# A change to a kernel

A Trainium2 kernel in raw Bass. Each change is traced through the code before it is run; then its result is given, and at the end why.

## The inputs

From the reference program:

~~~python
D_MODEL = 1024
BATCH = 1
SEQ = 128
DEPTH = 1
DEC_BATCH = 1
DEC_SEQ = 512
PAST_LEN = 256
GRID_W = 64
CONV_WIDTH = 512
CONV_K = 3
NA_HEADS = 8
NA_HEAD_DIM = 64
NA_WIDTH = NA_HEADS * NA_HEAD_DIM
WIN_H = 8
WIN_W = 16
COL_BLOCK = 16
COL_BAND = 32
PEER_HEADS = 8
PEER_KEY_DIM = 256
N_KEYS = 128
N_EXPERTS = N_KEYS * N_KEYS
PEER_TOPK = 16
PEER_BLOCK = 128
LN_EPS = 1e-5
NEG_INF = -1e30
ALPHA = (2 * DEPTH) ** 0.25
BETA = (8 * DEPTH) ** -0.25
IN_COLS = 3 * CONV_WIDTH + 3 * NA_WIDTH + 2 * D_MODEL
IN_SPLITS = (CONV_WIDTH, 2 * CONV_WIDTH, 3 * CONV_WIDTH,
             3 * CONV_WIDTH + NA_WIDTH, 3 * CONV_WIDTH + 2 * NA_WIDTH,
             3 * CONV_WIDTH + 3 * NA_WIDTH, 3 * CONV_WIDTH + 3 * NA_WIDTH + D_MODEL)
kernel_name = "hybrid_flow_shortconv_natten_peer_step"
_drawn_inputs = setup_inputs
def setup_inputs(seed: int = 0) -> dict:
    key = jax.random.key(seed)
    ks = jax.random.split(key, 24)
    def nrm(k, shape, s):
        return jax.random.normal(k, shape, jnp.float32) * s
    cache_shape = (DEC_BATCH, DEPTH, PAST_LEN, NA_HEADS, NA_HEAD_DIM)
    return {
        'x_prompt': nrm(ks[0], (BATCH, SEQ, D_MODEL), 1.0),
        'x_sample': nrm(ks[1], (DEC_BATCH, DEC_SEQ, D_MODEL), 1.0),
        'cache_k': nrm(ks[2], cache_shape, 1.0),
        'cache_v': nrm(ks[3], cache_shape, 1.0),
        'c': nrm(ks[4], (DEC_BATCH, D_MODEL), 1.0),
        'c_ctx': nrm(ks[5], (D_MODEL,), 1.0),
        'w_ada': nrm(ks[6], (DEPTH, D_MODEL, 6 * D_MODEL), 0.5 * D_MODEL ** -0.5),
        'b_ada': nrm(ks[7], (DEPTH, 6 * D_MODEL), 0.02),
        'w_in': nrm(ks[8], (DEPTH, D_MODEL, IN_COLS), D_MODEL ** -0.5),
        'conv_w': nrm(ks[9], (DEPTH, CONV_K, CONV_WIDTH), CONV_K ** -0.5),
        'w_conv_out': nrm(ks[10], (DEPTH, CONV_WIDTH, D_MODEL), CONV_WIDTH ** -0.5),
        'w_na_out': nrm(ks[11], (DEPTH, NA_WIDTH, D_MODEL), NA_WIDTH ** -0.5),
        'rpb': nrm(ks[12], (DEPTH, NA_HEADS, 2 * WIN_H - 1, 2 * WIN_W - 1), 0.1),
        'w_o': nrm(ks[13], (DEPTH, D_MODEL, D_MODEL), BETA * D_MODEL ** -0.5),
        'ln1_g': 1.0 + nrm(ks[14], (DEPTH, D_MODEL), 0.02),
        'ln1_b': nrm(ks[15], (DEPTH, D_MODEL), 0.02),
        'w_query': nrm(ks[16], (DEPTH, D_MODEL, PEER_HEADS * PEER_KEY_DIM), D_MODEL ** -0.5),
        'sub_keys': nrm(ks[17], (DEPTH, PEER_HEADS, 2, N_KEYS, PEER_KEY_DIM // 2), (PEER_KEY_DIM // 2) ** -0.5),
        'expert_u': nrm(ks[18], (DEPTH, N_EXPERTS, D_MODEL), D_MODEL ** -0.5),
        'expert_v': nrm(ks[19], (DEPTH, N_EXPERTS, D_MODEL), BETA),
        'ln2_g': 1.0 + nrm(ks[20], (DEPTH, D_MODEL), 0.02),
        'ln2_b': nrm(ks[21], (DEPTH, D_MODEL), 0.02),
    }
def setup_inputs(seed=0):
    import zlib
    import numpy as np
    out = dict(_drawn_inputs(seed))
    spreads = {}
    factors = {'cache_k': 7.762, 'cache_v': 6.773, 'rpb': 64.0, 'ln2_g': 8.702, 'ln2_b': 8.108}
    for name, (base, spread) in spreads.items():
        noise = np.random.default_rng([zlib.crc32(name.encode()), seed]).standard_normal(out[name].shape)
        drawn = base * np.exp(spread * noise) if base else spread * noise
        out[name] = __import__('jax').numpy.asarray(drawn.astype(out[name].dtype))
    for name, factor in factors.items():
        out[name] = (out[name] * factor).astype(out[name].dtype)
    return out
~~~

## The kernel

This version passes the check below. Parts that the changes do not touch are left out, as marked.

~~~python
from contextlib import ExitStack
import numpy as np
import concourse.bass as bass
from concourse import mybir
ALU = mybir.AluOpType
ACT = mybir.ActivationFunctionType
AX = mybir.AxisListType.X
F32 = mybir.dt.float32
U32 = mybir.dt.uint32
P = 128
D = 1024
KD = D // P
CTX, LAT = 128, 512
NT = CTX + LAT
TILES = NT // P
SECTIONS = ((0, CTX), (CTX, LAT))
GRID_W, ROWS = 64, 8
PAST = 256
HEADS, HD = 8, 64
WIN_W, COL_BLOCK, COL_BAND = 16, 16, 32
WIDE = COL_BLOCK + COL_BAND
BLOCKS = GRID_W // COL_BLOCK
RPB_H, RPB_W = 15, 31
PEER_HEADS, TOPK, NKEYS = 8, 16, 128
# ... lines 25 to 30 left out
SCALE = HD ** -0.5
# ... lines 32 to 35 left out
HALF = 512
MERGE = ("gconv", "gna", "branch")
# ... lines 38 to 42 left out
TURN = {e: n for n, e in enumerate(ORDER)}
# ... lines 44 to 46 left out
DTOK = len(DENSE) * P
KEYHALF = NKEYS // 2
STREAM = 2 * NKEYS
RING = 4
BATCH = 8
BATCHES = DTOK // BATCH
BAND_START = [min(max(j * COL_BLOCK - WIN_W // 2, 0), GRID_W - COL_BAND) for j in range(BLOCKS)]
MASK_OF = [0, 1, 1, 2]
def window_mask():
    m = np.zeros((P, 3, COL_BAND), np.float32)
    for j in (0, 1, 3):
        for p in range(P):
            q = j * COL_BLOCK + p % COL_BLOCK
            start = min(max(q - WIN_W // 2, 0), GRID_W - WIN_W)
            cols = BAND_START[j] + np.arange(COL_BAND)
            m[p, MASK_OF[j], (cols < start) | (cols >= start + WIN_W)] = NEG
    return m.reshape(P, 3 * COL_BAND)
def weight_loads():
    loads = [("ada", g) for g in range(4)]
    for n, g in enumerate(PROJ):
        loads.append(("in", 0, g))
        loads += [("ada", a) for a in ADA_AFTER[n]]
    loads += [("ada", a) for a in LATE_ADA]
    for s in range(2):
# ... lines 71 to 75 left out
        if s == 0:
            loads += [("ada", a) for a in LAST_ADA]
        loads += [("query", s, g) for g in range(4)]
    return loads
PROJ = (0, 2, 1, 5, 3, 4)
ADA_AFTER = ((), (4,), (5,), (6,), (7,), ())
LATE_ADA, LAST_ADA = (8, 9), (10, 11)
PROJ_AT = tuple(range(6)) + tuple(6 + 4 * n for n in range(7))
PROJ_CTX, PROJ_ALL = 6, PROJ_AT[-1]
ADA_AT = {0: (), 1: (8, 9), 2: (), 3: (), 4: ()}
SUMS_AT = {0: (), 1: (), 2: (8, 9), 3: (), 4: ()}
def mod_adds(g):
    return g + 1 if g < 4 else g + 2 if g < 10 else g + 3
def units():
    out = [("ctx", b, 0, 0) for b in range(2)]
    out += [("lat", hp, j, par) for hp in range(HEADS // 2) for j in range(BLOCKS) for par in range(2)]
    return out
UNITS = units()
NU = len(UNITS)
def exps_upto(n):
    return 4 * (n + 1) if n < 2 else 8 + (n - 1)
def outputs_upto(n):
    return n + 1 if n < 2 else 2 + (n - 1) // 2
def out_block(n):
    return n if n < 2 else 2 + (n - 2) // 2
def backbone(nc, x_prompt, x_sample, xT, ck_T, cache_v, c_T, w_ada, b_ada, w_in, convw_T, w_branch,
# ... lines 102 to 104 left out
    mods_d = nc.dram_tensor("mods_d", (2, 6 * D), F32, kind="Internal").ap()
    x1_d = nc.dram_tensor("x1_d", (NT, D), F32, kind="Internal").ap()
    u2_d = nc.dram_tensor("u2_d", (NT, D), F32, kind="Internal").ap()
    def rows(prompt, sample, e):
        return prompt[0] if e == 0 else sample[0, (e - 1) * P:e * P, :]
    with ExitStack() as ctx:
        def sem(name):
            return ctx.enter_context(nc.semaphore(name))
        arena = ctx.enter_context(nc.sbuf_tensor("arena", [P, 53184], F32))
        psum = ctx.enter_context(nc.psum_tensor("psum", [P, 8 * HALF], F32))
        def bank(b, n=1):
            return psum[:, b * HALF:(b + n) * HALF]
        YS, YS_LATE = bank(6, 2), bank(0, 2)
        def at(off, *shape):
            n = int(np.prod(shape))
            v = arena[:, off:off + n]
            if len(shape) == 2:
                v = v.rearrange("p (a b) -> p a b", b=shape[1])
            if len(shape) == 3:
                v = v.rearrange("p (a b c) -> p a b c", b=shape[1], c=shape[2])
            return v
        W_AT = [4096 * i for i in range(WSLOTS)] + [31744]
        W, W_FLAT, W_PARTS = [[at(o, *shape) for o in W_AT] for shape in ((KD, HALF), (KD * HALF,), (4, KD * P))]
        UR = [at(12288 + 1024 * i, D) for i in range(GROUP)]
        UT = at(20480, KD, NT)
        Aq, Bk, Cy = at(25600, 4, NT), at(28160, 4, NT), at(30720, 4, NT)
        YNA = [at(33280, 4, CTX), at(33792, 4, LAT)]
        CT = [at(33792, 4, CTX), at(35840, 4, LAT)]
        VB = at(35840, 2 * BLOCKS, HALF)
        MODS = at(35840, 6 * D)[0:2, :]
        CK = at(39936, 4, PAST)
        CV = at(40960, 2, HALF)
        WB = at(41984, HEADS, ROWS, WIDE)
        SK = at(45056, 2 * PEER_HEADS, NKEYS)
        DIAG = [at(9728 + P * i, P) for i in range(3)]
# ... lines 140 to 146 stand in the diff
        SG = [at(35328, 2, CTX), at(44032, 2, LAT)]
        MT = [at(33792, KD, CTX), at(25600, KD, LAT)]
        QT = [[at(o + 4 * P * i, 4, P) for i in range(2)] for o in (34816, 25600)]
        H = at(25600, KEYHALF, DTOK)
        RINGS = [at(8192 + 1024 * i, D) for i in range(RING)]
        XR = [at(18432, D)] + [at(40960 + 1024 * (e % 2), D) for e in range(1, TILES)]
        U2 = [at(19456, D)] + [at(29696 + 1024 * (e % 2), D) for e in range(1, TILES)]
        CANDS = [at({0: 12288}.get(e, 41984), PEER_HEADS, CAND) for e in range(TILES)]
        EQ = [at({0: 14336, 1: 28672}.get(e, 45056), PEER_HEADS, CAND) for e in range(TILES)]
        LATE = {e: at(o, 4, HALF) for e, o in ((1, 26624), (3, 35840), (4, 37888), (2, 39936))}
# ... lines 157 to 162 left out
        HOT_I = [at(8192, BATCH, NKEYS), UT[:, :, 4 * P:5 * P]]
        SUMMANDS = UR + RINGS[1:]
        DIGITS = {e: [at(2 * P * d, HK), at(2 * P * d + P, HK)] for d, e in enumerate(DENSE)}
# ... lines 166 to 172 left out
        SW = keep(4, NKEYS)
        SILP = at(small[0], KD, QUAD)
        PARTS4 = [at(small[0] + KD * QUAD + HALF * i, HALF) for i in range(2)]
        LEFT = keep(HEADS, ROWS, COL_BAND)
# ... lines 177 to 179 left out
        RIGHT_LOW = at(small[0], HEADS // 2, ROWS, COL_BAND)
        SPREAD = {e: keep(3, P) for e in DENSE}
        EID, GATE, DOTS = EID + [keep(HK).bitcast(U32)], GATE + [keep(HK)], DOTS + [keep(HK)]
        DGATE = {e: at(4 * P + P * d, HK) for d, e in enumerate(DENSE)}
        FIRST = keep(GROUP)
        TURNED = at(small[0], HK).bitcast(U32)
        MODT, CONVW, MASK, IOTA = keep(16, 2), keep(4, 3), keep(3, COL_BAND), keep(NKEYS)
# ... lines 187 to 194 left out
        RIGHT_HIGH = [buf[:, :, 0:CTX] for buf in (Aq, Bk)]
        PICKS = EID[0].bitcast(F32)
        BY_PICK = [TURNED, EID[1].bitcast(F32)]
        UPPER_UT, UPPER_PARTS, PART = 32, 40, 3072
        PARTS_AT = 41984
# ... lines 200 to 207 left out
        def bias_of(h, j):
            if j == 0:
                own = LEFT[:, h, :, :]
            elif j < BLOCKS - 1:
                off = BAND_START[j] - j * COL_BLOCK + COL_BLOCK
                own = WB[:, h, :, off:off + COL_BAND]
            elif h < HEADS // 2:
                own = RIGHT_LOW[:, h, :, :]
            else:
                half, n = divmod(h - HEADS // 2, 2)
                return RIGHT_HIGH[half][:, 2 * n:2 * n + 2, :].rearrange("p a (r c) -> p a r c", c=COL_BAND)
            return own.rearrange("p (a r) c -> p a r c", a=2)
        w_land = [sem(f"w_land{i}") for i in range(WSLOTS + 1)]
        part_land = [[sem(f"{kind}_land{c}") for c in range(4)] for kind in MERGE]
        consts_in, x_in, bias_in, ctx_in = sem("consts_in"), sem("x_in"), sem("bias_in"), sem("ctx_in")
        bada_in, keys_in = sem("bada_in"), sem("keys_in")
        cond_in, ada_out, ada_summed = sem("cond_in"), sem("ada_out"), sem("ada_summed")
        silu_step, ada_done, mod_added, modt_done, modt_ready = (
            sem("silu_step"), sem("ada_done"), sem("mod_added"), sem("modt_done"), sem("modt_ready"))
        u_ready, mods_out = sem("u_ready"), sem("mods_out")
        proj_done, proj_out, conv_step = sem("proj_done"), sem("proj_out"), sem("conv_step")
        kt_done, kt_out, cache_out, band_in = sem("kt_done"), sem("kt_out"), sem("cache_out"), sem("band_in")
        sc_done, s_scaled, win_step, max_done, exp_done = (
            sem("sc_done"), sem("s_scaled"), sem("win_step"), sem("max_done"), sem("exp_done"))
        bias_masked, diag_done = sem("bias_masked"), sem("diag_done")
        recip_done, norm_done, pt_done, pt_out, pv_done, po_out = (
            sem("recip_done"), sem("norm_done"), sem("pt_done"), sem("pt_out"), sem("pv_done"), sem("po_out"))
# ... lines 235 to 260 left out
        slot_of, before, last, counts, landed = {}, {}, {}, [0] * (WSLOTS + 1), {}
        for n, key in enumerate(loads):
# ... lines 263 to 270 left out
        def freed_by(key):
            kind = key[0]
            if kind == "ada":
                return ada_done, key[1] + 1
            if kind == "in":
                return proj_done, PROJ_AT[6 * key[1] + PROJ.index(key[2]) + 1]
            if kind in MERGE:
                return merge_done if kind == "branch" else gates_done, 8 * key[1] + 4 * key[2] + 4
            if kind == "out":
# ... lines 280 to 284 left out
        def merge_weights(pe, kind, s, hf, c):
            if hf == 0:
                weights(pe, (kind, s, 0))
            else:
                pe.wait_ge(part_land[MERGE.index(kind)][c], 16 * (s + 1))
            return W_PARTS[slot_of[kind, s, 1]][:, c, :].rearrange("p (k n) -> p k n", n=P)
        def sum_bank(g):
            return bank((4 if g < LATE_ADA[0] else 6) + g % 2)
# ... lines 293 to 299 stand in the diff
        def load_x1(eng, e):
            eng.dma_start(X1B[e], x1_d[e * P:(e + 1) * P, :]).then_inc(x1_in[e], 16)
        def load_norm(eng, s):
            for dst, src in zip(PRM2[s], (mods_d[s:s + 1, 5 * D:6 * D], ln2_g[0:1, :], ln2_b[0:1, :])):
                eng.dma_start(dst, src.partition_broadcast(P)).then_inc(prm2_in, 16)
        def value_load_of(n):
            return NKEYS + n
        def sum_slot(q):
            return q % len(SUMMANDS) if q < ROUND * GATE_ROUNDS else q % GROUP
        def landings():
# ... lines 310 to 317 left out
            for kind, e, k, slot in fetched:
                counts[slot] += 16
                out[kind, e, k] = counts[slot]
# ... lines 321 to 323 left out
        block = ctx.enter_context(nc.Block())
        @block.sync
        def _(sp):
            sp.wait_ge(cond_in, 48)
            for key in loads:
                if key == ("gconv", 1, 0):
                    sp.wait_ge(proj_out, PROJ_AT[6 + 4])
                    sp.wait_ge(conv_step, 28)
                    for j in range(BLOCKS):
                        for i in range(ROWS):
                            p0 = (i % 2) * GRID_W + BAND_START[j]
                            sp.dma_start(VB[(i % 4) * COL_BAND:(i % 4 + 1) * COL_BAND, 2 * j + i // 4, :],
                                         V[1][p0:p0 + COL_BAND, i // 2, :]).then_inc(band_in, 16)
                if key == ("branch", 1, 0):
                    sp.wait_ge(po_out, outputs_upto(NU - 1))
                if slot_of[key] == 3:
                    sp.wait_ge(merge_done, 16)
                dst, done = W_FLAT[slot_of[key]], w_land[slot_of[key]]
                if key[0] in MERGE and key[2] == 1:
                    if key[0] == "gconv":
                        for c in range(4):
                            sp.wait_ge(gates_done, 8 * key[1] + c + 1)
                            part = slice(c * KD * P, (c + 1) * KD * P)
                            for i, block in ((0, 6), (1, 8)):
                                own = W_PARTS[slot_of[MERGE[i], key[1], 1]]
                                sp.dma_start(own[:, c, :], w_in[block + 1, :, part]).then_inc(part_land[i][c], 16)
                            sp.wait_ge(merge_done, 8 * key[1] + c + 1)
                            own = W_PARTS[slot_of["branch", key[1], 1]]
                            sp.dma_start(own[:, c, :], w_branch[1, :, part]).then_inc(part_land[2][c], 16)
# ... lines 353 to 355 left out
                kind = key[0]
                if kind == "ada":
                    sp.dma_start(dst, w_ada[key[1]]).then_inc(done, 16)
                elif kind == "in":
                    sp.dma_start(dst, w_in[key[2]]).then_inc(done, 16)
                elif kind == "gconv":
                    sp.dma_start(dst, w_in[6 + key[2]]).then_inc(done, 16)
                elif kind == "gna":
                    sp.dma_start(dst, w_in[8 + key[2]]).then_inc(done, 16)
                elif kind == "branch":
                    sp.dma_start(dst, w_branch[key[2]]).then_inc(done, 16)
                elif kind == "out":
                    sp.dma_start(dst, w_o[key[2]]).then_inc(done, 16)
                else:
                    sp.dma_start(dst, w_query[key[2]]).then_inc(done, 16)
# ... lines 371 to 377 left out
            for n in range(STREAM):
# ... lines 379 to 393 left out
                if n < NKEYS:
                    src = expert_uT[n]
                else:
                    src = expert_v[0, (n - NKEYS) * NKEYS:(n - NKEYS + 1) * NKEYS, :]
                sp.dma_start(RINGS[n % RING], src).then_inc(ring_in[n % RING], 16)
# ... lines 399 to 403 left out
        def _(pool):
# ... lines 405 to 409 left out
            pool.dma_start(MASK, mask_in.rearrange("p (a b) -> p a b", b=COL_BAND)).then_inc(consts_in, 16)
            pool.dma_start(IOTA, iota_in).then_inc(consts_in, 16)
            pool.wait_ge(proj_out, 4)
            pool.dma_start(new_v[0, 0].rearrange("t h d -> t (h d)"), V[0][:, 0, :]).then_inc(cache_out, 16)
            pool.dma_start(SK, sub_keys_T).then_inc(keys_in, 16)
            pool.dma_start(WB, bias_rows).then_inc(bias_in, 16)
            def mask_bias(out, h0, h1, j):
                off = BAND_START[j] - j * COL_BLOCK + COL_BLOCK
                mask = MASK[:, MASK_OF[j]:MASK_OF[j] + 1, :].unsqueeze(1).to_broadcast([P, h1 - h0, ROWS, COL_BAND])
                pool.tensor_tensor(out, WB[:, h0:h1, :, off:off + COL_BAND], mask, ALU.add).then_inc(bias_masked, 1)
            pool.wait_ge(kt_out, 1)
            pool.dma_start(new_k[0, 0].rearrange("t h d -> t (h d)"), KTOK).then_inc(cache_out, 16)
            pool.wait_ge(mod_added, mod_adds(9) + 1)
            pool.dma_start(mods_d[:, 0:5 * D], MODS[:, 0:5 * D]).then_inc(mods_out, 16)
            pool.wait_ge(mods_out, 16)
            for c in range(4):
                pool.dma_start(CK[:, c, :], ck_T[c * P:(c + 1) * P, :]).then_inc(ctx_in, 16)
# ... lines 427 to 431 left out
            def score_rows(e, lo, hi):
                for k in range(lo, hi, 4):
# ... lines 434 to 487 left out
            mask_bias(RIGHT_LOW, 0, HEADS // 2, BLOCKS - 1)
            pool.wait_ge(mod_added, mod_adds(11))
# ... lines 490 to 492 left out
            for t in range(2):
                pool.dma_start(CV[:, t, :], cache_v[0, 0, t * P:(t + 1) * P].rearrange("t h d -> t (h d)")
                               ).then_inc(ctx_in, 16)
            pool.wait_ge(conv_step, 14)
            pool.wait_ge(kt_done, 1)
            pool.wait_ge(sc_done, 2)
            for i, half in enumerate(RIGHT_HIGH):
                h0 = HEADS // 2 + 2 * i
                for h in (h0, h0 + 1):
                    raw = WB[:, h, :, 0:COL_BAND].rearrange("p (a r) c -> p a r c", a=2)
                    mask = MASK[:, 2:3, :].unsqueeze(1).to_broadcast([P, 2, ROWS // 2, COL_BAND])
                    pool.tensor_tensor(bias_of(h, BLOCKS - 1), raw, mask, ALU.add).then_inc(bias_masked, 1)
            pool.wait_ge(bias_masked, 6)
            off = BAND_START[1]
            mask_bias(WB[:, :, :, off:off + COL_BAND], 0, HEADS, 1)
# ... lines 508 to 528 left out
        def _(pe):
            def ada(g):
                w = weights(pe, ("ada", g))
                if g >= LATE_ADA[0] + 2:
                    pe.wait_ge(mod_added, mod_adds(g - 2))
                elif g >= 2:
                    pe.wait_ge(ada_out, g - 1)
                for k in range(KD):
                    j = k % 4
                    mm = pe.matmul(bank(6 + g % 2)[QUAD * j:QUAD * (j + 1), :], SILP[:, k, :], w[:, k, :],
                                   start=k < 4, stop=k >= 4, tile_position=(0, QUAD * j))
                mm.then_inc(ada_done, 1)
            def ada_sum(g):
                pe.wait_ge(ada_out, g + 1)
                if g >= 2:
                    pe.wait_ge(mod_added, mod_adds(g - 2))
                pe.matmul(sum_bank(g)[0:2, :], SEL, PARTS4[g % 2], start=True, stop=True).then_inc(ada_summed, 1)
            def project(s, n):
                w = weights(pe, ("in", s, PROJ[n]))
                values = PROJ[n] == 5
                if s == 0:
                    i = n
                    if i >= 2:
                        pe.wait_ge(proj_out, i - 1)
                    for c in range(1 if values else 4):
                        for k in range(KD):
                            if n == 0:
                                pe.wait_ge(u_ready, 2 * (k + 1))
                            if values:
                                mm = pe.matmul(bank(i % 2), UT[:, k, 0:CTX], w[:, k, :], start=k == 0, stop=k == KD - 1)
                            else:
                                mm = pe.matmul(bank(i % 2)[:, c * P:(c + 1) * P], w[:, k, c * P:(c + 1) * P],
                                               UT[:, k, 0:CTX], start=k == 0, stop=k == KD - 1)
                    mm.then_inc(proj_done, 1)
                    return
                for c in range(4):
                    i = PROJ_AT[6 + n] + c
                    pe.wait_ge(proj_out, i - 1)
                    for k in range(KD):
# ... lines 568 to 570 left out
                        else:
                            mm = pe.matmul(bank(i % 2), w[:, k, c * P:(c + 1) * P], UT[:, k, CTX:NT],
# ... lines 573 to 576 left out
            ada(0)
            for g in range(1, 4):
                ada(g)
                ada_sum(g - 1)
            ada_sum(3)
            pe.wait_ge(mod_added, 5)
# ... lines 583 to 585 left out
            for n in range(6):
                project(0, n)
                if n:
                    for g in ADA_AFTER[n - 1]:
                        ada_sum(g)
                for g in ADA_AFTER[n]:
                    ada(g)
            pe.wait_ge(proj_out, PROJ_CTX)
            pe.wait_ge(mod_added, mod_adds(7))
            for c in range(4):
# ... lines 596 to 626 stand in the diff
                else:
                    pe.wait_ge(diag_done, n - 1)
                if n >= 2:
                    pe.wait_ge(pt_out, n - 1)
                for i in range(4):
                    out, src = bank(2 + n % 2)[:, i * P:(i + 1) * P], s_buf(n)[:, i * P:(i + 1) * P]
                    if n < 2:
                        mm = pe.transpose(out, src, IDN)
                    else:
# ... lines 636 to 678 stand in the diff
                    pe.wait_ge(dgelu_out, m - 3)
                elif m >= 2:
                    pe.wait_ge(ss_out, 4 * (TILES - 1))
                else:
                    pe.wait_ge(q_out, 4 * TILES)
                for i in range(2):
                    n = 2 * m + i
                    pe.wait_ge(ring_in[n % RING], 16 * (n // RING + 1))
# ... lines 687 to 698 left out
            def sum_round(r):
# ... lines 700 to 706 left out
                for hf in range(2):
                    for j in range(ROUND):
                        first = QUAD * (j % 2) + QUAD - 1 - r
                        mm = pe.matmul(bank(6 + hf)[QUAD * j:QUAD * (j + 1), :], COLUMNS[:, i + j // 2, first:first + QUAD],
                                       SUMMANDS[slots[j]][:, hf * HALF:(hf + 1) * HALF],
                                       start=r == 0, stop=r == ROUNDS - 1, tile_position=(0, QUAD * j))
                mm.then_inc(summed, 1)
            def spread(e):
                d = DENSE.index(e)
                pe.wait_ge(pick_step, PICKED[e])
                for i, src in enumerate((DIGITS[e][0], DIGITS[e][1], DGATE[e])):
                    mm = pe.transpose(bank(5 - d)[:, i * P:(i + 1) * P], src, IDN)
# ... lines 719 to 738 left out
            def value_half(n, d):
                own = H[:, n, d * P:(d + 1) * P] if n < KEYHALF else upper(n - KEYHALF, 1)[:, d, :]
                for hf in range(2):
                    mm = pe.matmul(bank(2 + 2 * d + hf), own, RINGS[value_load_of(n) % RING][:, hf * HALF:(hf + 1) * HALF],
# ... lines 743 to 751 left out
            def section(s):
                t0, n_tok = SECTIONS[s]
                tok = slice(t0, t0 + n_tok)
# ... lines 755 to 786 left out
                for e in tiles:
                    loc = slice((e - tiles[0]) * P, (e - tiles[0] + 1) * P)
# ... lines 789 to 798 left out
                if s == 0:
                    for g in LAST_ADA:
                        ada(g)
                    turn_u2(0)
                    for g in LAST_ADA:
                        ada_sum(g)
# ... lines 805 to 818 left out
                for i in range(4 * tiles[0], 4 * tiles[-1] + 4):
# ... lines 820 to 823 left out
                        pe.wait_ge(q_out, i - 1)
                    for c in range(4):
                        for k in range(KD):
                            mm = pe.matmul(bank(i % 2)[:, c * P:(c + 1) * P], w[:, k, c * P:(c + 1) * P],
                                           UT[:, k, e * P:(e + 1) * P], start=k == 0, stop=k == KD - 1)
                    mm.then_inc(q_done, 1)
                    if i == 4:
                        turn_u2(tiles[-1])
# ... lines 832 to 842 stand in the diff
                    spread(SPREAD_AT[m])
                if m == NUMBERS_AT:
                    rank_numbers()
                if m == WEIGHTS_AT:
                    rank_weights()
                expert_scores(m)
            for i in range(BATCHES):
                place(i)
# ... lines 851 to 858 left out
        def _(act):
            for dst, src in ((CT2, c_T), (SEL, sel_in), (IDN, ident_in)):
                act.dma_start(dst, src).then_inc(cond_in, 16)
# ... lines 862 to 870 left out
            for i in range(PROJ_CTX):
# ... lines 872 to 877 left out
                if PROJ[i] == 5:
                    dst, src = V[0][:, 0, :], bank(i % 2)
                else:
                    dst = {0: Aq, 2: Bk, 1: Cy, 3: Aq, 4: Bk}[PROJ[i]][:, :, 0:CTX]
                    src = bank(i % 2).rearrange("p (c t) -> p c t", t=P)
                act.activation(dst, src, ACT.Copy).then_inc(proj_out, 1)
            def take_projection():
                for i in range(PROJ_CTX, PROJ_ALL):
                    n, c = divmod(i - PROJ_CTX, 4)
# ... lines 887 to 889 left out
                    src = bank(i % 2)
                    if PROJ[n] == 5:
                        dst = V[1][:, c, :]
                    else:
                        dst = {0: Aq, 2: Bk, 1: Cy, 3: Aq, 4: Bk}[PROJ[n]][:, c, CTX:NT]
                    if PROJ[n] == 3:
                        dst = dst.rearrange("p (j r c) -> p r j c", j=BLOCKS, r=ROWS)
                        src = src.rearrange("p (r j c) -> p r j c", j=BLOCKS, c=COL_BLOCK)
                    act.activation(dst, src, ACT.Copy).then_inc(proj_out, 1)
                    if i == PROJ_CTX + 2:
                        gate_exponents(0)
# ... lines 901 to 913 stand in the diff
                parts = 4 if UNITS[n][0] == "ctx" else 1
                for i in range(parts):
                    v = s_buf(n)[:, i * (HALF // parts):(i + 1) * (HALF // parts)]
                    act.activation(v, v, ACT.Exp, bias=NMAX[:, n % 3, i:i + 1], accum_out=RSUM[:, n % 3, i:i + 1]
# ... lines 918 to 925 stand in the diff
                if kind == "lat" and par == 0:
                    return
                act.wait_ge(pv_done, n + 1)
                src = bank(4 + out_block(n) % 2)
                if kind == "ctx":
                    own = slice(HD * a, HD * a + HD)
                    act.activation(YNA[0][own], src[own].rearrange("p (a b) -> p a b", a=4),
                                   ACT.Copy).then_inc(po_out, 1)
                else:
                    dst = YNA[1][:, a, :].rearrange("p (r c) -> p r c", c=GRID_W)[:, :, j * COL_BLOCK:(j + 1) * COL_BLOCK]
                    act.activation(dst, src[:, 0:P].rearrange("p (r c) -> p r c", c=COL_BLOCK), ACT.Copy
                                   ).then_inc(po_out, 1)
            def gate_exponents(e):
# ... lines 939 to 953 stand in the diff
                        for g in ADA_AT[n]:
                            take_partial(g)
            def diagonal(n):
                act.wait_ge(recip_done, n + 1)
                if n >= 5:
                    act.wait_ge(pt_done, n - 2)
                act.activation(DIAG[n % 3], IDN, ACT.Copy, scale=RINV[:, n % 3, 0:1]).then_inc(diag_done, 1)
            def weigh(e):
# ... lines 962 to 965 left out
            def section(s):
# ... lines 967 to 969 left out
                else:
                    act.wait_ge(win_step, NU - 2)
                own = mods_d[s:s + 1, :]
                for n, row in ((0, own[:, 2 * D:3 * D]), (1, ln1_g[0:1, :]), (2, ln1_b[0:1, :]),
                               (3, own[:, 4 * D:5 * D]), (4, own[:, 3 * D:4 * D])):
                    act.dma_start(PRM[s][n], row.partition_broadcast(P)).then_inc(prm_in[s], 16)
                for i in range(8):
# ... lines 977 to 980 left out
                    src = bank(0, 2).rearrange("p (a b) -> p a b", a=2)[:, :, 0:n_tok]
                    act.activation(SG[s], src, ACT.Sigmoid).then_inc(sig_out, 1)
# ... lines 983 to 1021 left out
            def expert_gelu(m):
# ... lines 1023 to 1034 left out
                if m < KEYHALF // 2:
                    dst, src = H[:, 2 * m:2 * m + 2, :], bank(m % 4).rearrange("p (a b) -> p a b", a=2)
                else:
                    dst, src = upper(2 * m - KEYHALF, 2), bank(m % 4).rearrange("p (a b) -> p a b", a=4)
                act.activation(dst, src, ACT.Gelu).then_inc(dgelu_out, 1)
            def gate_hot(i):
                d, t0 = divmod(i * BATCH, P)
                act.wait_ge(hot_i, i + 1)
                for t in range(BATCH):
                    own = HOT_I[i % 2][:, t, :]
                    act.activation(own, own, ACT.Copy, scale=SPREAD[DENSE[d]][:, 2, t0 + t:t0 + t + 1]
# ... lines 1046 to 1061 left out
            attention(0, 2)
            section(0)
            take_projection()
            attention(2, NU)
# ... lines 1066 to 1091 left out
        def _(dve):
            def statistics(step, base, out):
                for hf in range(2):
                    dve.bn_stats(STAT[:, 6 * hf:6 * hf + 6], out[:, hf * HALF:(hf + 1) * HALF]).then_inc(step, 1)
# ... lines 1096 to 1110 left out
            def add_mods(g):
                dve.wait_ge(ada_summed, g + 1)
                own = MODS[:, g * HALF:(g + 1) * HALF]
                dve.tensor_tensor(own, own, sum_bank(g)[0:2, :], ALU.add).then_inc(mod_added, 1)
            for g in range(4):
                add_mods(g)
            dve.wait_ge(mod_added, 4)
            dve.tensor_scalar(MODS[:, D:2 * D], MODS[:, D:2 * D], 1.0, None, ALU.add).then_inc(mod_added, 1)
# ... lines 1119 to 1122 left out
            for k in range(KD):
                for s, (t0, n_tok) in enumerate(SECTIONS):
# ... lines 1125 to 1128 left out
            def convolve(s):
                (t0, n_tok), base, ct = SECTIONS[s], 14 * s, CT[s]
                own = slice(t0, t0 + n_tok)
                dve.wait_ge(proj_out, PROJ_AT[6 * s + 3])
                dve.tensor_tensor(Aq[:, :, own], Aq[:, :, own], Bk[:, :, own], ALU.mult).then_inc(conv_step, 1)
                dve.wait_ge(conv_step, base + 1)
                for c in range(4):
                    dve.tensor_scalar(ct[:, c, :], Aq[:, c, own], CONVW[:, c, 1:2], None, ALU.mult).then_inc(conv_step, 1)
                dve.wait_ge(conv_step, base + 5)
                for c in range(4):
                    o = ct[:, c, 1:n_tok]
                    dve.scalar_tensor_tensor(o, Aq[:, c, t0:t0 + n_tok - 1], CONVW[:, c, 0:1], o, ALU.mult, ALU.add
                                             ).then_inc(conv_step, 1)
                dve.wait_ge(conv_step, base + 9)
                for c in range(4):
                    o = ct[:, c, 0:n_tok - 1]
                    dve.scalar_tensor_tensor(o, Aq[:, c, t0 + 1:t0 + n_tok], CONVW[:, c, 2:3], o, ALU.mult, ALU.add
                                             ).then_inc(conv_step, 1)
                dve.wait_ge(conv_step, base + 13)
                dve.tensor_tensor(Cy[:, :, own], Cy[:, :, own], ct, ALU.mult).then_inc(conv_step, 1)
            dve.wait_ge(consts_in, 48)
            dve.tensor_scalar(RANKS, IOTA[:, 0:TOPK], float(NEXT), None, ALU.mult).then_inc(ranks_set, 1)
            convolve(0)
            for g in range(5, 8):
                add_mods(g)
            def window(n):
                kind, a, j, par = UNITS[n]
# ... lines 1156 to 1167 stand in the diff
                dve.wait_ge(s_scaled, n + 1)
                parts = 4 if kind == "ctx" else 1
                dve.tensor_reduce(NMAX[:, n % 3, 0:parts], s_buf(n).rearrange("p (a b) -> p a b", a=parts), AX, ALU.max,
                                  negate=True).then_inc(max_done, 1)
            def normalise(n):
                parts = 4 if UNITS[n][0] == "ctx" else 1
                dve.wait_ge(exp_done, exps_upto(n))
                dve.reciprocal(RINV[:, n % 3, 0:parts], RSUM[:, n % 3, 0:parts]).then_inc(recip_done, 1)
# ... lines 1176 to 1178 left out
                for i in range(parts):
                    v = s_buf(n)[:, i * (HALF // parts):(i + 1) * (HALF // parts)]
                    dve.tensor_scalar(v, v, RINV[:, n % 3, i:i + 1], None, ALU.mult).then_inc(norm_done, 1)
            def score(e, lo, hi):
                for k in range(lo, hi):
# ... lines 1184 to 1187 left out
            def attention(lo, hi):
                for n in range(lo, hi + 1):
                    if n < hi:
                        window(n)
                    if n > lo:
                        normalise(n - 1)
                    if lo == 0 and n == hi:
                        for g in LATE_ADA:
                            add_mods(g)
                        dve.wait_ge(mod_added, mod_adds(9))
                        dve.tensor_scalar(MODS[:, 4 * D:5 * D], MODS[:, 4 * D:5 * D], 1.0, None, ALU.add
                                          ).then_inc(mod_added, 1)
                    if lo == 2 and n < hi:
                        score(0, CTX_ROWS[1] + 3 * (n - 2) // 2, CTX_ROWS[1] + 3 * (n - 1) // 2)
            def route(e, part):
# ... lines 1203 to 1232 left out
                def best(lo):
                    for h in range(PEER_HEADS):
                        done(dve.max(TOPS[:, h, lo:lo + 8], CANDS[e][:, h, 0:KEPT]))
                def places(lo):
                    for h in range(PEER_HEADS):
                        done(dve.max_index(pos[:, h, lo:lo + 8], TOPS[:, h, lo:lo + 8], CANDS[e][:, h, 0:KEPT]))
# ... lines 1239 to 1335 left out
            def rank_keys(e, qg):
# ... lines 1337 to 1345 left out
                def best(c, lo):
                    o = (4 * qg + c) * TOPK + lo
                    return slice(o, o + 8)
                for lo in (0, 8):
                    for c in range(4):
                        src = sc[:, c * P:(c + 1) * P] if lo == 0 else SW[:, c, :]
                        dve.max(VAL[:, best(c, lo)], src).then_inc(topk_step, 1)
                    dve.wait_ge(topk_step, 20 * si + 4 + 12 * (lo // 8))
                    for c in range(4):
                        src = sc[:, c * P:(c + 1) * P] if lo == 0 else SW[:, c, :]
                        dve.max_index(idx[:, best(c, lo)], VAL[:, best(c, lo)], src).then_inc(topk_step, 1)
                    if lo == 0:
# ... lines 1358 to 1395 left out
            def values(lo, hi):
                for k in range(lo, hi):
                    g, b = divmod(k, GROUP)
                    add_value(0, k, UR[b], v_land[b], 16 * (g + 1))
            def late_values(lo, hi):
                for k in range(lo, hi):
# ... lines 1402 to 1421 left out
            def hot(i):
# ... lines 1423 to 1430 left out
                for dst, keys, done in ((HOT_I, keys_i, hot_i), (HOT_J, keys_j, hot_j)):
                    dve.tensor_tensor(dst[i % 2], keys.to_broadcast(full), IOTA.unsqueeze(1).to_broadcast(full),
                                      ALU.is_equal).then_inc(done, 1)
            def gate_products(i):
                d, t0 = divmod(i * BATCH, P)
                cols = slice(i * BATCH, (i + 1) * BATCH)
                src = bank(2 * (i % 2), 2).rearrange("p (t i) -> p i t", i=NKEYS)
                dve.wait_ge(placed, i + 1)
                own = H[:, :, cols]
                dve.tensor_tensor(own, src[:, 0:KEYHALF, :], own, ALU.mult)
                own = at(0, UPPER_UT, DTOK)[:, :, cols]
                dve.tensor_tensor(own, src[:, KEYHALF:KEYHALF + UPPER_UT, :], own, ALU.mult)
                own = UT[:, d:KD:2, 0:2 * P].rearrange("p q (c t) -> p c q t", c=2)[:, :, :, t0:t0 + BATCH]
                gate = src[:, KEYHALF + UPPER_UT:KEYHALF + UPPER_PARTS, :].rearrange("p (c q) t -> p c q t", c=2)
                dve.tensor_tensor(own, gate, own, ALU.mult)
                own = at(PARTS_AT, 3, PART)[:, :, 0:8 * DTOK].rearrange("p a (q t) -> p a q t", q=8)[:, :, :, cols]
                gate = src[:, KEYHALF + UPPER_PARTS:NKEYS, :].rearrange("p (a q) t -> p a q t", a=3)
                dve.tensor_tensor(own, gate, own, ALU.mult).then_inc(product, 1)
# ... lines 1449 to 1454 left out
            attention(0, 2)
# ... lines 1456 to 1462 left out
            attention(2, NU)
            score(0, CTX_ROWS[1] + 3 * (NU - 2) // 2, HK)
# ... lines 1465 to 1469 left out
            for n, (do, e, part) in enumerate(
# ... lines 1471 to 1502 left out
PICKED = {e: sum(PICKS_OF[a] for a in ORDER[:n + 1]) for n, e in enumerate(ORDER)}
# ... lines 1504 to 1520 left out
_OUTS = [((1, CTX, D), "y_prompt"), ((1, LAT, D), "y_sample"), ((1, 1, CTX, HEADS, HD), "new_k"),
         ((1, 1, CTX, HEADS, HD), "new_v")]
def bias_at():
    p, h, i, w = np.ogrid[0:P, 0:HEADS, 0:ROWS, 0:WIDE]
# ... lines 1525 to 1534 left out
    def tiles(w, parted=()):
# ... lines 1536 to 1566 left out
~~~

## The check

Each version is built for the chip and then run in the instruction-level simulator with its race detector on. The run must end, and the outputs must be finite and agree with the reference within bounds. A version can fail by a data race, a semaphore race, a deadlock, NaN or inf, wrong values, a read of memory that it has not written, or a refusal by the build. The simulator fills memory that was never written with NaN and refuses most reads of bytes that still belong to an earlier tile. The race detector takes semaphore waits and drains, with what follows from them, as order. Queue order serves between TensorE's matmuls and transposes, except in the row-tile case below; on another engine it does not order a compute instruction's write after an earlier compute instruction's read, whatever the distance. It also counts as data races, when nothing orders them, two engines on one PSUM bank and 32-partition quadrant, reads included; two matmuls from different row tiles of one tiling mode into one bank and quadrant; and two Pool instructions in which different Q7 cores both read or both write the same 16 partitions, the cores being counted from each operand's start partition. A wait on an engine's compute instruction covers its earlier compute instructions. Most reads of SBUF or PSUM bytes last written under another tensor's name are refused, padding included.

## Change 1, to the kernel above

~~~diff
--- before.py
+++ after.py
@@ -140,7 +140,7 @@
         V = [at(17408, 1, HALF), at(33792, TILES - 1, HALF)]
         KTOK = at(17920, HALF)
         S = [[at(12288 + HALF * i, HALF) for i in range(2)], [at(8192 + HALF * i, HALF) for i in range(3)]]
-        PT = [[at(13312 + HALF * i, HALF) for i in range(2)], [at(10240 + HALF * i, HALF) for i in range(2)]]
+        PT = [[at(13312 + HALF * i, HALF) for i in range(2)], [at(10240 + HALF * i, HALF) for i in range(4)]]
         PRM = [[at(12288 + 1024 * i, D) for i in range(5)],
                [at(35840 + 1024 * i, D) for i in range(5)]]
         XB = [at(17408, D), at(43008, D)]
@@ -293,7 +293,10 @@
         def s_buf(n):
             return S[0][n] if n < 2 else S[1][n % 3]
         def pt_buf(n):
-            return PT[0][n] if n < 2 else PT[1][n % 2]
+            return PT[0][n] if n < 2 else PT[1][n % 4]
+        def pair_half(b, n):
+            own = n % 2 * PAST
+            return bank(b + n // 2 % 2)[:, own:own + PAST]
         def all_stored(eng):
             eng.wait_ge(store_out[0], 80)
             eng.wait_ge(store_out[1], 48)
@@ -596,31 +599,29 @@
                 mm = pe.transpose(bank(4)[:, c * P:(c + 1) * P], Bk[:, c, 0:CTX], IDN)
             mm.then_inc(kt_done, 1)
             def scores(n):
-                kind, a, j, par = UNITS[n]
-                out = bank(n % 2)
-                if n == 0:
-                    pe.wait_ge(proj_out, PROJ_CTX)
+                pe.wait_ge(proj_out, PROJ_CTX)
+                par, out = UNITS[n][1], bank(n)
+                p = slice(HD * par, HD * par + HD)
+                for i in range(4):
+                    mm = pe.matmul(out[:, i * P:(i + 1) * P], Aq[p, i, 0:CTX], Bk[p, i, 0:CTX], start=True, stop=True)
+                mm.then_inc(sc_done, 1)
+            def scores_of_pair(n):
+                _, a, j, _ = UNITS[n]
                 if n == 2:
                     pe.wait_ge(proj_out, PROJ_ALL)
-                if n >= 2:
-                    pe.wait_ge(s_scaled, n - 1)
-                if n >= 4:
-                    pe.wait_ge(win_step, n - 3)
-                if kind == "ctx":
-                    for i in range(4):
-                        p = slice(HD * a, HD * a + HD)
-                        mm = pe.matmul(out[:, i * P:(i + 1) * P], Aq[p, i, 0:CTX], Bk[p, i, 0:CTX],
-                                       start=True, stop=True)
-                else:
-                    if n == 2:
-                        pe.wait_ge(ctx_in, 96)
-                        pe.wait_ge(mod_added, mod_adds(11))
-                    p = slice(HD * par, HD * par + HD)
-                    q = Aq[p, a, CTX + j * P:CTX + (j + 1) * P]
+                    pe.wait_ge(ctx_in, 96)
+                    pe.wait_ge(mod_added, mod_adds(11))
+                if n >= 6:
+                    pe.wait_ge(s_scaled, n - 2)
+                    pe.wait_ge(win_step, n - 4)
+                sides = [slice(HD * par, HD * par + HD) for par in range(2)]
+                for par, p in enumerate(sides):
                     k = Bk[p, a, CTX:NT].rearrange("p (r c) -> p r c", c=GRID_W)[:, :, BAND_START[j]:BAND_START[j] + COL_BAND]
-                    pe.matmul(out[:, 0:PAST].rearrange("p (r c) -> p r c", c=COL_BAND), q, k, start=True, stop=True)
-                    mm = pe.matmul(bank(6 + n % 2)[:, 0:PAST], q, CK[p, a, :], start=True, stop=True)
-                mm.then_inc(sc_done, 1)
+                    pe.matmul(pair_half(0, n + par).rearrange("p (r c) -> p r c", c=COL_BAND),
+                              Aq[p, a, CTX + j * P:CTX + (j + 1) * P], k, start=True, stop=True)
+                for par, p in enumerate(sides):
+                    pe.matmul(pair_half(6, n + par), Aq[p, a, CTX + j * P:CTX + (j + 1) * P], CK[p, a, :],
+                              start=True, stop=True).then_inc(sc_done, 1)
             def turn(n):
                 if n < 2:
                     pe.wait_ge(norm_done, 4 * (n + 1))
@@ -636,43 +637,56 @@
                         mm = pe.matmul(out, src, DIAG[n % 3], start=True, stop=True)
                 mm.then_inc(pt_done, 1)
             def mix(n):
-                kind, a, j, par = UNITS[n]
-                o = out_block(n)
+                a, o = UNITS[n][1], out_block(n)
                 pe.wait_ge(pt_out, n + 1)
-                if o >= 2:
-                    pe.wait_ge(po_out, o - 1)
                 if n == 0:
                     pe.wait_ge(kt_out, 1)
                 out = bank(4 + o % 2)
-                if kind == "ctx":
-                    for i in range(4):
-                        h = 2 * i + a
-                        mm = pe.matmul(out[HD * a:HD * a + HD, i * P:(i + 1) * P],
-                                       V[0][:, 0, h * HD:(h + 1) * HD], pt_buf(n)[:, i * P:(i + 1) * P],
-                                       start=True, stop=True)
-                else:
-                    if n == 2:
-                        pe.wait_ge(band_in, 16 * BLOCKS * ROWS)
-                    h = 2 * a + par
-                    for i in range(4):
+                for i in range(4):
+                    h = 2 * i + a
+                    mm = pe.matmul(out[HD * a:HD * a + HD, i * P:(i + 1) * P],
+                                   V[0][:, 0, h * HD:(h + 1) * HD], pt_buf(n)[:, i * P:(i + 1) * P],
+                                   start=True, stop=True)
+                mm.then_inc(pv_done, 1)
+            def mix_of_pair(n):
+                _, a, j, _ = UNITS[n]
+                o = out_block(n)
+                pe.wait_ge(pt_out, n + 2)
+                pe.wait_ge(po_out, o - 1)
+                if n == 2:
+                    pe.wait_ge(band_in, 16 * BLOCKS * ROWS)
+                out = bank(4 + o % 2)
+                for i in range(4):
+                    for par in range(2):
+                        h = 2 * a + par
                         v = VB[:, 2 * j + i, h * HD:(h + 1) * HD] if i < 2 else CV[:, i - 2, h * HD:(h + 1) * HD]
-                        mm = pe.matmul(out[HD * par:HD * par + HD, 0:P], v, pt_buf(n)[:, i * P:(i + 1) * P],
+                        mm = pe.matmul(out[HD * par:HD * par + HD, 0:P], v, pt_buf(n + par)[:, i * P:(i + 1) * P],
                                        start=i == 0, stop=i == 3)
-                mm.then_inc(pv_done, 1)
-            def attention(lo, hi):
-                for n in range(lo, hi + 3):
-                    if n < hi:
+                        if i == 3:
+                            mm.then_inc(pv_done, 1)
+            def context_attention():
+                for n in range(5):
+                    if n < 2:
                         scores(n)
-                    if lo + 2 <= n < hi + 2:
+                    if 2 <= n < 4:
                         turn(n - 2)
-                    if n >= lo + 3:
+                    if n >= 3:
                         mix(n - 3)
-                    if lo == 0:
-                        for g in SUMS_AT[n]:
-                            ada_sum(g)
-                        for g in ADA_AT[n]:
-                            ada(g)
-                pe.wait_ge(po_out, outputs_upto(hi - 1))
+                    for g in SUMS_AT[n]:
+                        ada_sum(g)
+                    for g in ADA_AT[n]:
+                        ada(g)
+                pe.wait_ge(po_out, 2)
+            def latent_attention():
+                for n in range(2, NU + 4, 2):
+                    if n < NU:
+                        scores_of_pair(n)
+                    if 4 <= n < NU + 2:
+                        turn(n - 2)
+                        turn(n - 1)
+                    if n >= 6:
+                        mix_of_pair(n - 4)
+                pe.wait_ge(po_out, outputs_upto(NU - 1))
             def expert_scores(m):
                 b = bank(m % 4)
                 if m >= 4:
@@ -832,11 +846,11 @@
                     if i > 4 * tiles[0]:
                         key_scores(i - 1)
                 key_scores(4 * tiles[-1] + 3)
-            attention(0, 2)
+            context_attention()
             section(0)
             for n in range(6):
                 project(1, n)
-            attention(2, NU)
+            latent_attention()
             section(1)
             for m in range(KEYHALF):
                 if m in SPREAD_AT:
@@ -901,13 +915,13 @@
             act.wait_ge(kt_done, 1)
             act.activation(KTOK, bank(4), ACT.Copy).then_inc(kt_out, 1)
             def scale(n):
-                act.wait_ge(sc_done, n + 1)
+                act.wait_ge(sc_done, n + 1 if n < 2 else n // 2 * 2 + 2)
                 if n >= 3:
                     act.wait_ge(pt_done, n - 2)
                 if UNITS[n][0] == "ctx":
-                    dst, src = s_buf(n), bank(n % 2)
+                    dst, src = s_buf(n), bank(n)
                 else:
-                    dst, src = s_buf(n)[:, PAST:HALF], bank(6 + n % 2)[:, 0:PAST]
+                    dst, src = s_buf(n)[:, PAST:HALF], pair_half(6, n)
                 act.activation(dst, src, ACT.Copy, scale=SCALE).then_inc(s_scaled, 1)
             def exponents(n):
                 act.wait_ge(max_done, n + 1)
@@ -918,8 +932,8 @@
                                    ).then_inc(exp_done, 1)
             def take_turned(n):
                 act.wait_ge(pt_done, n + 1)
-                if n >= 2:
-                    act.wait_ge(pv_done, n - 1)
+                if n >= 6:
+                    act.wait_ge(pv_done, n - 3)
                 act.activation(pt_buf(n), bank(2 + n % 2), ACT.Copy).then_inc(pt_out, 1)
             def take_out(n):
                 kind, a, j, par = UNITS[n]
@@ -939,15 +953,16 @@
                 act.wait_ge(pick_step, PICKED[e] - PICKS_OF[e] + SUB_AT)
                 act.activation(SMAX, SMAX, ACT.Exp).then_inc(gexp_done, 1)
             def attention(lo, hi):
-                for n in range(lo, hi + 3):
+                late = 3 if lo == 0 else 5
+                for n in range(lo, hi + late):
                     if n < hi:
                         scale(n)
                     if lo < n <= hi:
                         exponents(n - 1)
                     if lo + 2 <= n <= hi + 1:
                         take_turned(n - 2)
-                    if n >= lo + 3:
-                        take_out(n - 3)
+                    if n >= lo + late:
+                        take_out(n - late)
                     if lo < n <= hi and n > 2:
                         diagonal(n - 1)
                     if lo == 0:
@@ -1156,12 +1171,12 @@
                 if kind == "lat":
                     if n == 2:
                         dve.wait_ge(bias_masked, 7)
-                    dve.wait_ge(sc_done, n + 1)
+                    dve.wait_ge(sc_done, n // 2 * 2 + 2)
                     if n >= 3:
                         dve.wait_ge(pt_done, n - 2)
                     h = 2 * a + par
-                    v, src = [buf[:, 0:PAST].rearrange("p (a r c) -> p a r c", a=2, c=COL_BAND)
-                              for buf in (s_buf(n), bank(n % 2))]
+                    v, src = [buf.rearrange("p (a r c) -> p a r c", a=2, c=COL_BAND)
+                              for buf in (s_buf(n)[:, 0:PAST], pair_half(0, n))]
                     dve.scalar_tensor_tensor(v, src, SCALE,
                                              bias_of(h, j), ALU.mult, ALU.add).then_inc(win_step, 1)
                     dve.wait_ge(win_step, n - 1)
~~~

### Trace

1. Hunks in order.
 - `PT[1]` grows from two to four buffers: arena 10240 to 12288.
 - `pt_buf` indexes `n % 4`. New `pair_half(b, n)` gives `bank(b + n // 2 % 2)`, columns `n % 2 * PAST` onward.
 - PE scores split: `scores` for context (banks 0 and 1), `scores_of_pair` for latent (banks 0/1 and 6/7). For latent units `sc_done` still rises on the CK matmuls; waits on `s_scaled`, `win_step` change.
 - PE mixes split: `mix_of_pair` interleaves the two `par` halves in bank `4 + o % 2`, waits `pt_out`, `po_out`, `band_in`. `attention` becomes `context_attention` and `latent_attention`.
 - Two call sites renamed.
 - ACT `scale` waits on an even `sc_done` and reads `pair_half(6, n)`.
 - ACT `take_turned` waits `pv_done` n - 3, from n = 6.
 - ACT `attention` takes outputs five trips late in the latent part.
 - DVE `window` waits the same even `sc_done` and reads `pair_half(0, n)`.

2. Space of `PT[1]`. The new buffers are 11264 to 11776 and 11776 to 12288. `S[1]` covers 8192 to 9728 and `DIAG` 9728 to 10112, so neither overlaps. The same floats are the tail of the weight slot at 8192 and `RINGS[3]`. Earlier PE weight reads there precede `turn(4)` on PE, and `take_turned(4)` waits `pt_done` 5, which covers them. Later, the sync engine waits `sp.wait_ge(po_out, outputs_upto(NU - 1))` at `("branch", 1, 0)`; `po_out` follows `pv_done`, which follows the PT reads. The guards of the ring and gather loads are in lines left out, so nothing rests on them.

3. Reuse of `pt_buf`. Unit 6 writes buffer 2, last held by unit 2. The wait is `pv_done` 3, and units 0, 1, 2 make three increments. Unit 7 waits 4, with unit 3 fourth, since `mm.then_inc` fires for `par` 0 and then `par` 1 at `i == 3`. Units 2 to 5 have buffers 2, 3, 0, 1 with no previous occupant in `PT[1]`. The reuse is ordered.

4. Does the new schedule hang? PE trip 2 issues pair (2,3), `sc_done` 4. Trip 4 issues pair (4,5) with no reuse wait, then `turn(2)` and `turn(3)`, wanting `diag_done` 1 and 2 and `pt_out` 1 and 2.
 ACT trip 3 gives `diagonal(2)`; trip 4 runs `scale(4)` (`sc_done` 6, `pt_done` 2), `take_turned(2)` and `diagonal(3)`.
 PE trip 6 needs `s_scaled` 4 and `win_step` 2, available from ACT and DVE on units 2 and 3. Then `turn(4)` needs `diag_done` 3 (ACT trip 5), and `mix_of_pair(2)` needs `pt_out` 4, given by `take_turned(3)` in ACT trip 5.
 ACT trip 8 needs `sc_done` 10 from PE trip 8, whose waits are `s_scaled` 6 and `win_step` 4; both come earlier. `take_out(3)` then waits `pv_done` 4 from `mix_of_pair(2)`.
 Last trips: PE reaches `mix_of_pair(NU - 2)` at n = NU + 2, and ACT reaches `take_out(NU - 1)` at n = NU + 4. No cycle appears in the printed lines.

5. Output banks. Block 2 takes bank 4 after `po_out` 1, block 3 bank 5 after 2, block 4 bank 4 after 3, where the third increment is block 2's. Within a pair, `par` 0 writes partitions 0 to 63 and `par` 1 writes 64 to 127, with K = 128 for both. These are different column tiles on different quadrants. The Trainium skill's page on PSUM clears written-bits per bank and quadrant, so one group's `start` leaves the other's partial sum alone. The interleaving is sound.

6. Bank reuse of the scores between pairs. Pair (2,3) has `2 // 2 % 2` = 1, banks 1 and 7; pair (4,5) has banks 0 and 6; pair (6,7) banks 1 and 7 again. Before pair 6, `s_scaled` 4 covers ACT on units 2 and 3, and `win_step` 2 covers DVE on the same units. Readers wait `n // 2 * 2 + 2`: unit 2 waits 4, unit 3 waits 4. Thus no reader touches a bank while PE still fills the pair's other half, and the `sc_done` wait also covers the earlier band matmuls. ACT reads bank 7 and DVE bank 1, so these two engines do not meet there.

7. The two matmuls inside one pair. For n = 2 the first loop issues:
 `pe.matmul(pair_half(0, n + par)..., Aq[p, a, CTX + j * P:...], k, start=True, stop=True)`.
 With `par` 0, `p` is partitions 0 to 63, and the destination is bank 1, columns 0 to 255, all 128 output partitions. With `par` 1, `p` is partitions 64 to 127, and the destination is bank 1, columns 256 to 511, again all 128 partitions.
 Is that one row tile? Both operands start at partition 0 in one and at 64 in the other, with 64 rows each. The Trainium skill's page on TensorE says the row position comes from where the operands start in SBUF, so these are row tiles 0 and 64 of the same tiling mode.
 Does anything stand between them? The loop has no wait inside; the preceding waits are all before the first matmul. Queue order is what remains, and the check excepts row tiles from it.
 Do disjoint columns help? The PSUM page says collisions are by bank and quadrant, not address, and that two TensorE writes from different row tiles of one tiling mode into one bank and quadrant raise the error. All four quadrants are shared.

8. What the old code did here. The band scores went to `bank(n % 2)`, and even units always have `par` 0, odd units `par` 1. So row tile 0 only wrote bank 0 and row tile 64 only bank 1; likewise bank 6 and bank 7. The old context scores and the new `scores` keep this with `bank(n)`. The pairing loses that separation.

9. The second loop repeats the problem: `pair_half(6, 2)` and `pair_half(6, 3)` are both in bank 7, from `CK[0:64]` and `CK[64:128]`, back to back with no wait; the `then_inc(sc_done, 1)` on the first is awaited by PE nowhere in between. A middle pair, n = 16, gives `16 // 2 % 2` = 0 and puts both in bank 0 and then both in bank 6. The last pair, n = 32, does the same.

10. Written bits in step 7's bank. Each matmul is `start=True, stop=True`, a group of one, so clearing bits over the bank loses no data. The values in order would be right; the fault is only that the writes may overlap in time.

11. Weighing. Space, buffer reuse, semaphore counts and output interleaving close on printed lines. The pair score matmuls do not: two row tiles write one bank and all its quadrants, unordered, on every schedule, first at n = 2 in bank 1. The forecast is a data race on PSUM reported at the first latent pair, before any value is compared.

Verdict before the run: it fails with a data race (chance of passing: 4 in 100).

### Result

The version failed with a data race.

~~~text
PsumBankConflict: PSUM bank conflict (core 0): PE WRITE(psum) and the earlier PE WRITE(psum) both use PSUM bank 1, partitions 0-31, and nothing orders them: the earlier instruction is PE instruction #873 and engine PE is only synchronized with PE instructions through #872. PSUM collision: two Tensor Engine matmuls from different row tiles (stationary operands at SBUF partitions 0 and 64, tiling mode 64x128) write the same PSUM bank quadrant (partitions 0-127 and 0-127) without ordering. The PE array runs different row tiles of one tiling mode concurrently; on trn2 this is NRT error 1004 (PSUM_COLLISION) at 4 or more fp32 columns per matmul and silently wrong sums at 1-2 columns.
Prior Instruction I-4647 :  PE Matmult wait:S[mod_added]>=14 out=[dt.float32@psum_set+512:[[4096, 128], [1, 256]]] in=[dt.float32@arena_set+28288:[[53184, 64], [64, 8], [1, 32]], dt.float32@arena_set+25728:[[53184, 64], [1, 128]]] start_tensor_calc=True stop_tensor_calc=True tile_size=(64, 128) tile_position=(0, 0) 
Current Instruction I-4648 :  PE Matmult out=[dt.float32@psum_set+768:[[4096, 128], [1, 256]]] in=[dt.float32@arena_set+3432064:[[53184, 64], [64, 8], [1, 32]], dt.float32@arena_set+3429504:[[53184, 64], [1, 128]]] start_tensor_calc=True stop_tensor_calc=True tile_size=(64, 128) tile_position=(64, 0) 
~~~

## Trying a fix

Steps 7 to 9 already hold this fault. I-4647 (partitions 0, `tile_position=(0, 0)`) and I-4648 (64) are the band matmuls of units 2 and 3, in bank 1 at 512 and 768. Each row tile needs its own bank; one bank per unit supplies it, if DVE's read follows ACT's.

~~~diff
--- before.py
+++ after.py
@@ -296,6 +296,5 @@
             return PT[0][n] if n < 2 else PT[1][n % 4]
         def pair_half(b, n):
-            own = n % 2 * PAST
-            return bank(b + n // 2 % 2)[:, own:own + PAST]
+            return bank(6 * (n // 2 % 2) + n % 2)[:, b:b + PAST]
         def all_stored(eng):
             eng.wait_ge(store_out[0], 80)
@@ -621,5 +620,5 @@
                               Aq[p, a, CTX + j * P:CTX + (j + 1) * P], k, start=True, stop=True)
                 for par, p in enumerate(sides):
-                    pe.matmul(pair_half(6, n + par), Aq[p, a, CTX + j * P:CTX + (j + 1) * P], CK[p, a, :],
+                    pe.matmul(pair_half(PAST, n + par), Aq[p, a, CTX + j * P:CTX + (j + 1) * P], CK[p, a, :],
                               start=True, stop=True).then_inc(sc_done, 1)
             def turn(n):
@@ -922,5 +921,5 @@
                     dst, src = s_buf(n), bank(n)
                 else:
-                    dst, src = s_buf(n)[:, PAST:HALF], pair_half(6, n)
+                    dst, src = s_buf(n)[:, PAST:HALF], pair_half(PAST, n)
                 act.activation(dst, src, ACT.Copy, scale=SCALE).then_inc(s_scaled, 1)
             def exponents(n):
@@ -1173,4 +1172,5 @@
                         dve.wait_ge(bias_masked, 7)
                     dve.wait_ge(sc_done, n // 2 * 2 + 2)
+                    dve.wait_ge(s_scaled, n + 1)
                     if n >= 3:
                         dve.wait_ge(pt_done, n - 2)
~~~

Row tile 0 now writes only banks 0 and 6, row tile 64 only 1 and 7; pairs alternate 6/7 and 0/1, so the waits from n = 6 still cover reuse. The new risk is ACT and DVE reading one bank; the added `s_scaled` wait orders them. `window(n)` already needed that count before its reduction, and `scale(n)`, which raises it, needs no `win_step` of unit n, so no cycle is added. Remaining risk is a fault hidden behind the first, in the paired mixes or in left-out lines. Chance of passing: 88 in 100.

The patched version passed the check.

The run confirms that separate banks for the two row tiles clear the race, and the check finds no other fault behind it; the patched version was not run on a chip. This cures the fault and keeps the pairs, the score banks alternating between pairs, and the interleaved mixes. It gives up the freedom of ACT's and DVE's score reads of one unit to overlap. The wait on `sc_done` kept before the new one is redundant, since `scale(n)` makes it.

## Why change 1 failed

The rule comes from the check's text and the Trainium skill's page on PSUM: different row tiles of one tiling mode may not write one bank and quadrant unordered, and disjoint columns do not help. In the first kernel `bank(n % 2)` and `bank(6 + n % 2)`, with `par` alternating, kept the row tiles in separate banks. A chip would be harmed: the page reports error 1004 at 4 or more fp32 columns, and these matmuls write 256.

The trace in hindsight. Step 7 decided it, with the right pair, bank and row tiles.

Step 2 argues from the wrong unit in "precede `turn(4)` on PE, and `take_turned(4)` waits `pt_done` 5". The new buffers, 11264 to 12288, are indices 2 and 3, first written by `take_turned(2)` and `take_turned(3)`, which wait `pt_done` 3 and 4. Its conclusion survives, since `turn(2)` also follows the projections on PE.

The same step left the guards of the ring and gather loads to lines left out.

Step 9's collision in bank 7 was not run, as the check stopped in bank 1; the patched version removes it too. The patched version also keeps the four PT buffers, the interleaved mixes and the late `take_out`, so the check finds no fault in what steps 2, 3 and 5 passed. It keeps the pair waits of steps 4 and 6 as well, with one DVE wait added, and the run ended without a deadlock. Step 6's remark that ACT and DVE do not meet in a bank holds for the failing version; in the patched one they share a bank, and the added wait orders them.

To carry over. When matmuls on partitions 0 to 63 and 64 to 127 are brought together to run as a pair, compute each one's PSUM bank and quadrants: two row tiles of one tiling mode need different banks or different quadrants, or a wait or an explicit drain between them, even with disjoint columns.
